# A change to a kernel

A Trainium2 kernel in raw Bass. Each change is traced through the code before it is run; then its result is given, and at the end why.

## The inputs

From the reference program:

~~~python
D_MODEL = 1024
BATCH = 1
SEQ = 512
DEPTH = 2
HEAD_DIM = 64
EPS = 1e-6
N_BRANCH = 3
CONV_WIDTH = D_MODEL
CONV_KERNEL = 31
RET_HEADS = 4
RET_QK_DIM = D_MODEL // RET_HEADS
RET_V_DIM = 2 * RET_QK_DIM
RET_CHUNK = 128
RET_THETA = 10000.0
ATTN_HEADS = D_MODEL // HEAD_DIM
ATTN_KV_HEADS = 4
ATTN_WINDOW = 128
ATTN_BLOCK = 128
ROPE_THETA = 500000.0
ROPE_DIM = HEAD_DIM // 4
IN_SPLITS = (
    2 * CONV_WIDTH,
    CONV_WIDTH,
    RET_HEADS * RET_QK_DIM,
    RET_HEADS * RET_QK_DIM,
    RET_HEADS * RET_V_DIM,
    RET_HEADS * RET_V_DIM,
    ATTN_HEADS * HEAD_DIM,
    ATTN_KV_HEADS * HEAD_DIM,
    ATTN_KV_HEADS * HEAD_DIM,
    ATTN_HEADS * HEAD_DIM,
    N_BRANCH * D_MODEL,
)
IN_WIDTH = sum(IN_SPLITS)
DEPTH_2 = 1
CHUNK = 64
GM_BLOCK = 128
GM_GROUP_DIM = 128
GM_WIDTH = D_MODEL
GM_GROUPS = GM_WIDTH // GM_GROUP_DIM
HG_DK = 128
HG_DV = 128
HG_HEADS = D_MODEL // 128
HG_KWIDTH = HG_HEADS * HG_DK
HG_WIDTH = HG_HEADS * HG_DV
HG_CHUNK = 16
def setup_inputs(seed=0):
    out = dict(first_inputs(seed))
    for name, value in second_inputs(seed + 1).items():
        if name != "x":
            out[name + "_2"] = value
    return out
def setup_inputs(seed=0):
    import zlib
    import numpy as np
    out = dict(_drawn_inputs(seed))
    spreads = {}
    factors = {'conv_b': 3.066,
     'conv_ln_g': 5.144,
     'conv_ln_b': 5.909,
     'q_norm_g': 8.0,
     'k_norm_g': 8.0,
     'attn_sink': 8.0}
    for name, (base, spread) in spreads.items():
        noise = np.random.default_rng([zlib.crc32(name.encode()), seed]).standard_normal(out[name].shape)
        drawn = base * np.exp(spread * noise) if base else spread * noise
        out[name] = __import__('jax').numpy.asarray(drawn.astype(out[name].dtype))
    for name, factor in factors.items():
        out[name] = (out[name] * factor).astype(out[name].dtype)
    return out
~~~

## The kernel

This version passes the check below. Parts that the changes do not touch are left out, as marked.

~~~python
import concourse.bass as bass
from concourse import mybir
from contextlib import ExitStack
P = 128
T = 512
PRIMED = 1
D = 1024
NT = D // P
DEPTH = 2
TAPS = 31
PAD = TAPS // 2
EARLY, EARLY_GLU, EARLY_PIECE = 4, 8, 12
# ... lines 13 to 16 left out
CHUNK16 = 16
SEGMENTS = (16, 32, 64, 128)
FF = 2816
FF_GROUPS = (8, 8, 6)
ALPHA = 2.0 ** 0.25
# ... lines 22 to 30 stand in the diff
N_SLABS = 4 * BLOCK_G + 4 * 22 + 2 + 8 + 2 * 22 + 8 * 3
C_NORM, C_CB, C_CG, C_CLB = 0, 8, 16, 24
C_DW = 32
C_BG = C_DW + 8 * TAPS
C_QG, C_KG = C_BG + 24, C_BG + 25
C_SINK = C_BG + 26
C_RD = C_SINK + 16
NVEC = C_RD + 8
B_LN0, B_IN, B_GM, B_LB, B_OG, B_LN1, B_LN2, B_PLE = 0, 16, 80, 96, 112, 120, 136, 152
NVEC2 = 160
U_SIZE = 14208
U_A, U_B, U_C, U_VT, U_SG, U_T, U_VF, U_DT = 0, 2048, 4096, 6144, 8192, 10240, 12288, 13312
def build(nc, ins, out, xsave):
    f32, f32r, i16, i32 = mybir.dt.float32, mybir.dt.float32r, mybir.dt.int16, mybir.dt.int32
    A = mybir.ActivationFunctionType
    O = mybir.AluOpType
    AX = mybir.AxisListType.X
    ctx = ExitStack()
    with ctx:
        def sb(name, shape, dt=f32):
            return ctx.enter_context(nc.sbuf_tensor(name, shape, dt))
# ... lines 52 to 56 left out
        zhi = sb("zhi", [P, NT, T], f32r)
        zlo = sb("zlo", [P, NT, T], f32r)
# ... lines 59 to 61 left out
        amask = sb("amask", [P, 3 * P])
        ident = sb("ident", [P, P])
# ... lines 64 to 66 left out
        vec = sb("vec", [P, NVEC])
        vec2 = sb("vec2", [P, NVEC2])
        dist = sb("dist", [P, 896], i16)
        sm = sb("sm", [P, 112])
        lbs = sb("lbs", [P, 40])
        U = sb("U", [P, U_SIZE])
        gem = ctx.enter_context(nc.psum_tensor("gem", [P, 4, T], f32))
        xp = ctx.enter_context(nc.psum_tensor("xp", [P, 4, T], f32))
        def tiles(off, n, w=T):
# ... lines 76 to 89 stand in the diff
        DT = U[:, U_DT:U_DT + 896]
        RS = U[:, U_DT:U_DT + T]
        KA = tiles(U_A, 2)
        VTA = tiles(U_VT, 4, 256)
        QR = [U[:, a:a + T] for a in (U_B, U_B + T, U_B + 2 * T, U_B + 3 * T,
# ... lines 95 to 106 stand in the diff
        F1, F2, BC, EB, ENB, E3, QS, KD = (U[:, n * T:(n + 1) * T] for n in range(8))
        KE, QD, VFH, SMK = (U[:, n * T:(n + 1) * T] for n in (8, 9, 10, 13))
        KT, VTK = tiles(11 * T, 4, P), tiles(12 * T, 4, P)
        KES, QDS = (dict(zip(SEGMENTS, [first] + [U[:, n * T:(n + 1) * T] for n in rest]))
                    for first, rest in ((KE, (14, 16, 18)), (QD, (15, 17, 19))))
        SS = tiles(20 * T, 3, P)
        at, DEC, KF, QF = 21 * T, {}, {}, {}
        for w in SEGMENTS:
            DEC[w], KF[w], QF[w] = (U[:, a:a + T // w] for a in range(at, at + 3 * T // w, T // w))
            at += 3 * T // w
        OH, OSQ, HT = (U[:, n * T:(n + 1) * T] for n in (22, 23, 24))
        VG = XC = tiles(0, 8)
        MG2 = PL = tiles(U_C, 8)
        SGB = tiles(U_SG, 4)
        GW = U[:, U_SG + 1024:U_SG + 2048].rearrange("p (a b) -> p a b", a=NT)
        GB = U[:, U_T + 1024:U_T + 2048].rearrange("p (a b) -> p a b", a=NT)
        VNT = tiles(U_VF, 2)
# ... lines 124 to 130 stand in the diff
        raw_in = [sem(f"raw_in{i}") for i in range(2)]
        hi_done, lo_done, slab_done = sem("hi_done"), sem("lo_done"), sem("slab_done")
        evac = [sem(f"evac{b}") for b in range(4)]
        const_in, x_in, x_out, tab_in, vec_in = (sem(n) for n in ("const_in", "x_in", "x_out", "tab_in", "vec_in"))
        x_first = [sem(f"x_first{i}") for i in range(4)]
        gm_in, gb_in, p_in, out_done = (sem(n) for n in ("gm_in", "gb_in", "p_in", "out_done"))
        consts, passed = sem("consts"), sem("passed")
        sq_ready, sq_added, sq_sum, ssq, rstd = (sem(n) for n in ("sq_ready", "sq_added", "sq_sum", "ssq", "rstd"))
        ln_part, ln_mean, ln_cent, ln_rest, ln_off, ln_dsq, ln_var, ln_mul, ln_out = (sem(n) for n in (
            "ln_part", "ln_mean", "ln_cent", "ln_rest", "ln_off", "ln_dsq", "ln_var", "ln_mul", "ln_out"))
        h_ready, z_ready = sem("h_ready"), sem("z_ready")
        layer_done, out_ready = sem("layer_done"), sem("out_ready")
        lg_ready, dt_arg, dt_ready, roped = sem("lg_ready"), sem("dt_arg"), sem("dt_ready"), sem("roped")
        vt_done, vt_ready, score_done, st_ready = (sem(n) for n in ("vt_done", "vt_ready", "score_done", "st_ready"))
        pv_done, o_ready, conv_done = sem("pv_done"), sem("o_ready"), sem("conv_done")
        osum, omean, ocent, osq, ossq, ovar, orstd = (sem(n) for n in (
# ... lines 147 to 155 stand in the diff
        f_ready, lf_ready, scan_done, gap_ready, eb_ready, gap_exp, ke_ready, qd_ready = (sem(n) for n in (
            "f_ready", "lf_ready", "scan_done", "gap_ready", "eb_ready", "gap_exp", "ke_ready", "qd_ready"))
        klev_ready, lev_ready = sem("klev_ready"), sem("lev_ready")
        hg_t, hg_tr, hg_sc, hg_sel, hg_p, hg_up, hg_inter = (sem(n) for n in (
            "hg_t", "hg_tr", "hg_sc", "hg_sel", "hg_p", "hg_up", "hg_inter"))
        hg_osq, hg_var, hg_rstd = sem("hg_osq"), sem("hg_var"), sem("hg_rstd")
        vn_ready, vn_t, vnt_ready, gm_done, gm_read = (sem(n) for n in (
            "vn_ready", "vn_t", "vnt_ready", "gm_done", "gm_read"))
        sg_used = sem("sg_used")
        block = ctx.enter_context(nc.Block())
        def apart(eng):
            eng.sem_inc(passed, 1)
        @block.sync
        def _(sp):
# ... lines 170 to 182 left out
            sp.wait_ge(x_out, 16 * (DEPTH - 1))
        @block.gpsimd
        def _(pool):
# ... lines 186 to 191 left out
            def low(G, k):
                pool.wait_ge(hi_done, G * 4 + (k + 1))
                for h in range(2):
                    c = slice(h * NT * P // 2, (h + 1) * NT * P // 2)
# ... lines 196 to 206 stand in the diff
            pe.wait_ge(consts, 1)
            def gemm(G, k, outs, first=None):
                pe.wait_ge(lo_done, G * 4 + (k + 1))
                for bank, uses, terms in outs:
                    pe.wait_ge(evac[bank], uses + PRIMED)
                    for n, (r, hi, lo) in enumerate(terms):
                        if first is not None:
                            pe.wait_ge(first[0], first[1] + (n + 1))
# ... lines 215 to 219 left out
                        mm = pe.matmul(o, wl, hi, start=False, stop=(n == len(terms) - 1))
                mm.then_inc(slab_done, 1)
# ... lines 222 to 227 left out
            def abreast(G, ks, uses, first, k0=0):
# ... lines 229 to 231 left out
                for r in range(NT):
                    pe.wait_ge(h_ready, first + (r + 1))
                    for k in ks:
# ... lines 235 to 238 left out
                        mm = pe.matmul(o, wl, hhi[:, r, :], start=False, stop=(r == NT - 1))
                        if r == NT - 1:
                            mm.then_inc(slab_done, 1)
            def half(G, k, uses, first=None):
                gemm(G, k, [((2 * k + j) % 4, uses + (2 * k + j) // 4,
                             [(4 * j + r, zhi[:, r, :], zlo[:, r, :]) for r in range(4)]) for j in range(2)], first)
# ... lines 245 to 258 left out
            def layer(L):
# ... lines 260 to 284 left out
                def scores(hd, j):
# ... lines 286 to 291 left out
                    for r in range(2):
                        mm = pe.matmul(xp[:, 2 + j % 2, :], QK[:, 2 + r, j * P:(j + 1) * P], QK[:, r, :],
                                       start=(r == 0), stop=(r == 1))
                    mm.then_inc(score_done, 1)
                def pv(hd, v):
# ... lines 297 to 300 left out
                    for j in range(4):
                        mm = pe.matmul(xp[:, v % 2, :], VT[:, j, v * P:(v + 1) * P], ST[:, j, :],
# ... lines 303 to 323 left out
                def ret_out(G, u, hd):
                    for k in range(4):
                        half(G, k, u, (z_ready, L * 40 + hd * 4 + PRIMED) if k == 0 else None)
# ... lines 327 to 355 left out
                pe.wait_ge(conv_done, L * 4 + 4)
                for v in range(2):
                    pe.wait_ge(evac[2 + v], u + 2 + PRIMED)
                    for tb in range(4):
# ... lines 360 to 466 stand in the diff
                    hslab(G, 2, u)
                    zslab(G, 3, u)
                G, u = g0 + ATT_OUT[0], u0 + ATT_OUT[1]
                zslab(G, 1, u, (z_ready, L * 40 + 16 + PRIMED))
# ... lines 471 to 498 left out
            def head_products(p, G, u, cuts):
                def rows(a, b):
                    for n in range(a, b):
# ... lines 502 to 508 left out
                        mm = pe.matmul(gem[:, k, :], wl, hhi[:, r, :], start=False, stop=(r == NT - 1))
                        if r == NT - 1:
                            mm.then_inc(slab_done, 1)
                def score(bank, keys, queries):
                    for tb in range(4):
                        c = slice(tb * P, (tb + 1) * P)
                        mm = pe.matmul(xp[:, bank, c], keys[:, c], queries[:, c], start=True, stop=True)
# ... lines 516 to 519 left out
                for n, src in enumerate((KES[P], VFH)):
                    for tb in range(4):
                        mm = pe.transpose(xp[:, n, tb * P:(tb + 1) * P], src[:, tb * P:(tb + 1) * P], ident[:, :])
# ... lines 523 to 535 left out
                for tb in range(3):
                    mm = pe.matmul(xp[:, 2, tb * P:(tb + 1) * P], KT[:, tb, :], VTK[:, tb, :], start=True, stop=True)
# ... lines 538 to 630 left out
        def _(act):
# ... lines 632 to 640 left out
            def high(G, k, free=True):
                act.wait_ge(raw_in[k % 2], G * 32 + 16 * (k // 2 + 1))
                if free:
                    act.wait_ge(slab_done, G * 4 + (k - 3) + PRIMED)
                act.activation(whi[:, k % 4, :], raw[:, k % 2, :], A.Copy).then_inc(hi_done, 1)
            def tick(G, k):
                high(G, k + 3)
                act.wait_ge(slab_done, G * 4 + (k + 1) + PRIMED)
            def read(k, dst, func, bias=0.0, scale=1.0, bank=None):
                b = k % 4 if bank is None else bank
                act.activation(dst, gem[:, b, :], func, bias=bias, scale=scale).then_inc(evac[b], 1)
            def log_exp():
                act.preload_act_table_set("natural_log_exp_and_others")
            def inv_sqrt(dst, src, n, eps, count):
                act.activation(dst, src, A.Ln, bias=eps, scale=1.0 / n)
                act.drain()
                act.activation(dst, dst, A.Exp, scale=-0.5).then_inc(count, 1)
            def square(n, i, src):
                if i >= 3:
                    act.wait_ge(sq_added, 5 * n + (i - 2))
                act.activation(TT[:, i % 2 if i else 2, :], src, A.Square).then_inc(sq_ready, 1)
# ... lines 662 to 664 left out
            def shifted_root(n):
                act.wait_ge(ln_off, (0, None, 1, 2)[n] + 1)
                act.activation(DSQ, xp[:, 1, :], A.Square, scale=1.0 / D).then_inc(ln_dsq, 1)
                act.wait_ge(ln_var, (0, None, 1, 2)[n] + 1)
                inv_sqrt(RS, VAR, 1.0, EPS5, rstd)
            def centered(n, i, src):
                act.wait_ge(ln_cent, 8 * n + i + 1)
                square(DEPTH + n, i, src)
            def affine(n, i, src, gcol, count=None):
                act.wait_ge(ln_mul, (0, None, 8, 16)[n] + i + 1)
                act.activation(yr[:, i, :], src, A.Identity, bias=vec2[:, gcol + NT + i:gcol + NT + i + 1],
                               scale=vec2[:, gcol + i:gcol + i + 1]).then_inc(ln_out if count is None else count, 1)
            log_exp()
            high(0, 0, False)
            for i in range(NT):
# ... lines 680 to 692 stand in the diff
                        tick(g0 + (it + GLU[0]), k)
                        if k % 2 == 0:
                            act.wait_ge(evac[k + 1], u0 + (it + GLU[1]) + PRIMED)
                            read(k, SG[:, k // 2, :], A.Sigmoid)
                log_exp()
                act.wait_ge(vec_in, L * 16 + 16)
                act.activation(NEGLG, vec[:, C_RD:C_RD + 8], A.Exp).then_inc(lg_ready, 1)
# ... lines 700 to 717 left out
                def o_read(hd, v):
                    act.wait_ge(pv_done, L * 16 + hd * 4 + (v + 1))
                    act.activation(OT[:, v, :], xp[:, v % 2, :], A.Copy).then_inc(o_ready, 1)
                def gates(G, hd):
                    act.wait_ge(dt_arg, L * 4 + hd + 1)
                    act.activation(DT, DT, A.Exp).then_inc(dt_ready, 1)
# ... lines 724 to 764 left out
                tick(G + 1, 2)
                read(2, VF[:, 0, :], A.Copy)
                act.wait_ge(ovar, L * 4 + 4)
                inv_sqrt(RS, xp[:, 1, :], T, EPS, orstd)
                tick(G + 1, 3)
                read(3, VF[:, 1, :], A.Copy)
                for v in range(2):
                    act.wait_ge(vt_done, L * 18 + 16 + v + 1)
# ... lines 773 to 818 stand in the diff
                    with act.Fori(0, 4) as it:
                        G, u = g0 + (it + ph[0]), u0 + (it + ph[1])
                        for k in range(4):
                            tick(G, k)
                            if k % 2 == 0:
                                act.wait_ge(evac[k + 1], u + PRIMED)
                                read(k, SG[:, k // 2, :], A.Sigmoid, bias=vec[:, bass.ds(it * 2 + (base + k // 2), 1)])
# ... lines 826 to 835 left out
                with act.Fori(0, 2) as it:
                    for k in range(4):
                        tick(g0 + (it + CONV_GATE[0]), k)
                        i = it * 4 + k
                        act.wait_ge(z_ready, L * 40 + 24 + it * 4 + PRIMED)
                        read(k, SG[:, k, :], A.Silu)
                        act.wait_ge(cn, L * 8 + i + 1)
                        act.activation(TT[:, 2 + k % 2, :], TT[:, k % 2, :], A.Silu,
                                       bias=vec[:, bass.ds(i + C_CLB, 1)], scale=vec[:, bass.ds(i + C_CG, 1)])\
                            .then_inc(cs, 1)
                act.preload_act_table(A.Sigmoid)
                act.wait_ge(z_ready, L * 40 + 32 + PRIMED)
# ... lines 848 to 980 left out
            for i in range(NT):
# ... lines 982 to 984 left out
                act.activation(VNT[:, i % 2, :], xp[:, i % 2, :], A.Copy).then_inc(vnt_ready, 1)
# ... lines 986 to 991 left out
            act.wait_ge(z_ready, DEPTH * 40 + 16 + PRIMED)
# ... lines 993 to 999 left out
            act.wait_ge(z_ready, DEPTH * 40 + 24 + PRIMED)
            high(Gp, 3)
            shifted_root(2)
            act.wait_ge(slab_done, Gp * 4 + 1 + PRIMED)
            read(0, PL[:, 0, :], A.Copy)
            high(Gp, 4)
            read(1, PL[:, 1, :], A.Copy)
            affine(2, 0, XC[:, 0, :], B_LN1)
# ... lines 1008 to 1019 stand in the diff
                tick(Gp, k)
                act.wait_ge(sg_used, max(k - 2 - 3, 0) + PRIMED)
                read(k, SGB[:, k % 4, :], A.Sigmoid, bias=col(B_PLE, k - 2))
            m0 = 0
            act.preload_act_table(A.Silu)
            for g, n in enumerate(FF_GROUPS):
                with act.Fori(0, n // 2) as it:
                    for k in range(2, 6):
                        Gf = Gp + (it + (2 + m0 // 4))
                        tick(Gf, k)
                        if k % 2 == 0:
                            act.wait_ge(z_ready, it * 2 + (DEPTH * 40 + 24 + sum(FF_GROUPS[:g])) + PRIMED)
# ... lines 1032 to 1050 left out
        def _(dve):
            tt, ts, stt = dve.tensor_tensor, dve.tensor_scalar, dve.scalar_tensor_tensor
            dve.sem_inc(z_ready, 1)
# ... lines 1054 to 1058 left out
            def split(hi, lo, src, count):
                dve.tensor_copy(hi, src)
                dve.drain()
                tt(lo, src, hi.bitcast(f32), O.subtract).then_inc(count, 1)
# ... lines 1063 to 1066 left out
            def ln_tiles(n, src, make):
                def center(i):
                    stt(src(i), xp[:, 0, :], -2.0 / D, src(i), O.mult, O.add).then_inc(ln_cent, 1)
                for i in range(4):
# ... lines 1071 to 1074 left out
                    elif i > 1:
                        last = tt(TT[:, 3, :], TT[:, 3, :], src(i), O.add)
                last.then_inc(ln_part, 1)
# ... lines 1078 to 1094 left out
                tt(TT[:, 3, :], TT[:, 3, :], src(6), O.add).then_inc(ln_rest, 1)
# ... lines 1096 to 1101 left out
            def ln_shifted(n, src, each=None):
                def shift(i):
                    stt(src(i), xp[:, 1, :], -1.0 / D, src(i), O.mult, O.add)
                m = (0, None, 1, 2)[n]
                dve.wait_ge(ln_dsq, m + 1)
                dve.wait_ge(ssq, DEPTH + n + 1)
# ... lines 1108 to 1126 stand in the diff
            def layer(L):
                g0, u0 = L * LAYER_GROUPS, L * LAYER_USES
                def product(G, k):
                    dve.wait_ge(slab_done, G * 4 + (k + 1) + PRIMED)
                dve.wait_ge(vec_in, L * 16 + 16)
                dve.wait_ge(rstd, L + 1)
                for i in range(NT):
                    stt(TT[:, i % 2, :], XN[:, i, :], vec[:, C_NORM + i:C_NORM + i + 1], RS, O.mult, O.mult)
# ... lines 1135 to 1215 left out
                def center(hd):
                    dve.wait_ge(omean, L * 4 + hd + 1)
                    for v in range(4):
                        stt(OT[:, v, :], xp[:, 0, :], -1.0 / T, OT[:, v, :], O.mult, O.add).then_inc(ocent, 1)
# ... lines 1220 to 1222 left out
                def gated(hd):
                    dve.drain()
                    dve.wait_ge(orstd, L * 4 + hd + 1)
                    for v in range(0, 4, 2):
                        for w in (v, v + 1):
                            tt(OT[:, w, :], OT[:, w, :], RS, O.mult)
                        dve.drain()
                        for w in (v, v + 1):
                            dve.tensor_copy(zhi[:, w, :], OT[:, w, :])
# ... lines 1232 to 1239 stand in the diff
                            tt(yr[:, o, :], gem[:, b, :], yr[:, o, :], O.add).then_inc(evac[b], 1)
                G, u = g0 + QKV0[0], u0 + QKV0[1]
                dve.drain()
                dve.wait_ge(lg_ready, L + 1)
# ... lines 1244 to 1273 left out
                conv(EARLY + 3, HEAD_CUT, TAPS)
                gated(3)
                def square(n):
                    dve.drain()
# ... lines 1278 to 1293 stand in the diff
                    dve.wait_ge(a_rot, L * 10 + n + 1)
# ... lines 1295 to 1350 stand in the diff
                    tt(acc, get(0), get(1), O.add)
                    for i in range(2, NT):
                        dve.drain()
                        last = tt(acc, acc, get(i), O.add)
                    return last
# ... lines 1356 to 1370 left out
                for i in range(1, NT):
                    tt(TT[:, 1 + i % 2, :], y[i], y[i], O.mult)
                    dve.drain()
                    last = tt(TT[:, 0, :], TT[:, 0, :], TT[:, 1 + i % 2, :], O.add)
                last.then_inc(cssq, 1)
# ... lines 1376 to 1467 left out
            def half(t, n):
                return t.rearrange("p (s h) -> p s h", h=2)[:, :, n]
# ... lines 1470 to 1647 left out
def _matmul_layout(m, cols=None):
# ... lines 1649 to 1678 left out
        def ret_out(h):
            put(wr[h].transpose(2, 1, 3, 0, 4))
# ... lines 1681 to 1721 left out
    at = 0
# ... lines 1723 to 1761 left out
    amask = np.zeros((P, 3 * P), f)
# ... lines 1763 to 1789 left out
~~~

## The check

Each version is built for the chip and then run in the instruction-level simulator with its race detector on. The run must end, and the outputs must be finite and agree with the reference within bounds. A version can fail by a data race, a semaphore race, a deadlock, NaN or inf, wrong values, a read of memory that it has not written, or a refusal by the build. The simulator fills memory that was never written with NaN and refuses most reads of bytes that still belong to an earlier tile.

## Change 1, to the kernel above

~~~diff
--- before.py
+++ after.py
@@ -22,9 +22,9 @@
 RMS_EPS = 1e-6
 LN_EPS = 1e-5
 LAYER_GROUPS = 39
-LAYER_USES = 43
+LAYER_USES = 49
 GLU, QKV0, RET, RET3, ATT, ATT_OUT, CONV_GATE, CONV_OUT, RET_GATE, W_OUT = (
-    (0, 0), (4, 4), (6, 6), (18, 21), (21, 25), (25, 29), (29, 33), (31, 35), (35, 39), (37, 41))
+    (0, 0), (4, 4), (6, 6), (18, 21), (21, 25), (25, 35), (29, 39), (31, 41), (35, 45), (37, 47))
 BLOCK_G = DEPTH * LAYER_GROUPS
 BLOCK_U = DEPTH * LAYER_USES
 HG, GM_V, HG_OUT, GM_U, GM_OUT, MIX_OUT, PLE = (0, 8, 10, 14, 16, 20, 22)
@@ -76,14 +76,11 @@
             return U[:, off:off + n * w].rearrange("p (a b) -> p a b", a=n)
         def width(n):
             return 3 * P if n in (1, 2) else 2 * P
-        def scores_of(s, n):
-            first, second = (0, 1) if s < 8 else (2, 3)
-            if n in (0, 3):
-                c = (n // 3) * 2 * P
-                return gem[:, first, c:c + 2 * P]
-            return gem[:, second, 0:3 * P] if n == 1 else xp[:, 2, 0:3 * P]
-        def turned_of(n):
-            return {0: xp[:, 0, 0:2 * P], 3: xp[:, 0, 2 * P:4 * P], 1: xp[:, 1, 0:3 * P], 2: xp[:, 0, 0:3 * P]}[n]
+        BLOCK_SETS = ((0, 3), (1,), (2,))
+        def scores_of(t, hf):
+            return gem[:, hf, :] if t % 2 == 0 else (gem[:, 2, :] if hf == 0 else xp[:, 2, :])
+        def spans(c):
+            return [(n, slice(i * 2 * P, i * 2 * P + width(n))) for i, n in enumerate(BLOCK_SETS[c])]
         QK, OT, ST, SG, TT, VF = (tiles(U_A, 4), tiles(U_B, 4), tiles(U_C, 4), tiles(U_SG, 4),
                                   tiles(U_T, 4), tiles(U_VF, 2))
         VT = tiles(U_VT, 4)
@@ -95,12 +92,11 @@
                                       U_A + 2 * T, U_A + 3 * T, U_C, U_C + T)]
         NORMED = [KA[:, 0, :], KA[:, 1, :]] + QR
         RT = [U[:, a:a + T] for a in (U_C + 2 * T, U_C + 3 * T, U_VT + 2 * T)]
-        BLOCKS = (0, 3, 1, 2)
-        PBS = [{n: U[:, a + c:a + c + width(n)] for n, c in zip(BLOCKS, (0, 2 * P, 4 * P, 7 * P))}
-               for a in (U_T, U_T + 10 * P)]
-        PTA, PTB, PTC = U[:, U_C + 2 * T:U_C + 3 * T], U[:, U_C + 3 * T:U_C + 3 * T + 3 * P], \
-            U[:, U_VT + 2 * T:U_VT + 2 * T + 3 * P]
-        PTS = {0: PTA[:, 0:2 * P], 3: PTA[:, 2 * P:4 * P], 1: PTB, 2: PTC}
+        PB = [[U[:, U_T:U_T + T], U[:, U_T + T:U_T + 2 * T]],
+              [U[:, U_T + 8 * P:U_T + 11 * P], U[:, U_T + 11 * P:U_T + 14 * P]],
+              [U[:, U_T + 14 * P:U_T + 17 * P], U[:, U_T + 17 * P:U_T + 20 * P]]]
+        PT = [U[:, U_C + 2 * T:U_C + 3 * T], U[:, U_C + 3 * T:U_C + 4 * T]]
+        TH = U[:, U_VT + 2 * T:U_VT + 3 * T]
         ZT = [U[:, U_VT + 3 * T:U_VT + 4 * T], U[:, U_VF + T:U_VF + 2 * T]]
         MG, XN = tiles(U_A, 8), tiles(U_C, 8)
         DSQ, VAR = U[:, U_VF:U_VF + T], U[:, U_VF + T:U_VF + 2 * T]
@@ -124,7 +120,9 @@
         GW2 = tiles(U_SG + 1024, 2)
         NEGLG, NSK, DW = sm[:, 0:8], sm[:, 8:24], sm[:, 24:56]
         EPS, EPS5, ONE = sm[:, 56:57], sm[:, 57:58], sm[:, 58:59]
-        MX, NM, RSUM, ES, DEN, REC = (sm[:, c:c + 4] for c in (59, 63, 67, 71, 75, 79))
+        MX, DEN = sm[:, 59:63], sm[:, 63:67]
+        NM, SX, RSUM, ES = ([sm[:, c:c + 4], sm[:, c + 4:c + 8]] for c in (67, 75, 83, 91))
+        REC = [sm[:, c:c + 4] for c in (99, 103, 107)]
         LB, OML, NBF, LBT = lbs[:, 0:8], lbs[:, 8:16], lbs[:, 16:24], lbs[:, 24:40]
         def sem(name):
             return ctx.enter_context(nc.semaphore(name))
@@ -147,9 +145,10 @@
             "osum", "omean", "ocent", "osq", "ossq", "ovar", "orstd"))
         a_sq, a_ssq, a_rs, a_kn, a_rot, a_rope = (sem(n) for n in (
             "a_sq", "a_ssq", "a_rs", "a_kn", "a_rot", "a_rope"))
-        s_done, m_ready, s_read, p_exp, p_ready = (sem(n) for n in (
-            "s_done", "m_ready", "s_read", "p_exp", "p_ready"))
-        t_done, t_ready, ao_done, ao_read = (sem(n) for n in ("t_done", "t_ready", "ao_done", "ao_read"))
+        s_done, m_ready, p_exp, r_ready, p_ready0, p_ready1 = (sem(n) for n in (
+            "s_done", "m_ready", "p_exp", "r_ready", "p_ready0", "p_ready1"))
+        t_done, t_ready, ao_done, ao_read, th_ready = (sem(n) for n in (
+            "t_done", "t_ready", "ao_done", "ao_read", "th_ready"))
         csum, cmean, cssq, cvar, crstd, cn, cs = (sem(n) for n in (
             "csum", "cmean", "cssq", "cvar", "crstd", "cn", "cs"))
         lb_arg, lb_exp, lb_ready = (sem(n) for n in ("lb_arg", "lb_exp", "lb_ready"))
@@ -196,11 +195,34 @@
                     part = pool.tensor_tensor(wlo[:, k % 4, c], raw[:, k % 2, c], whi[:, k % 4, c].bitcast(f32),
                                               O.subtract)
                 part.then_inc(lo_done, 1)
-            with pool.Fori(0, N_SLABS // 4) as G:
-                for k in range(4):
-                    low(G, k)
-            for k in range(N_SLABS % 4):
-                low(N_SLABS // 4, k)
+            def probabilities(L, t):
+                c = t % 3
+                pool.wait_ge(r_ready, L * 16 + t // 3 * 2 + c)
+                for hf in range(2):
+                    last = pool.tensor_scalar(PB[c][hf], PB[c][hf], REC[c][:, hf:hf + 1], None, O.mult)
+                last.then_inc(p_ready1, 1)
+            def lows(a, b):
+                while a % 4 and a < b:
+                    low(a // 4, a % 4)
+                    a += 1
+                if a // 4 < b // 4:
+                    with pool.Fori(a // 4, b // 4) as G:
+                        for k in range(4):
+                            low(G, k)
+                for n in range(max(a, b // 4 * 4), b):
+                    low(n // 4, n % 4)
+            at = 0
+            for L in range(DEPTH):
+                first = (L * LAYER_GROUPS + ATT[0]) * 4 + 11
+                lows(at, first)
+                for p in range(9):
+                    if p:
+                        probabilities(L, 3 * p - 1)
+                    if p < 8:
+                        low((first + p) // 4, (first + p) % 4)
+                        probabilities(L, 3 * p + 1)
+                at = first + 8
+            lows(at, N_SLABS)
         @block.tensor
         def _(pe):
             pe.sem_inc(slab_done, 1)
@@ -360,107 +382,112 @@
                         mm = pe.transpose(xp[:, 2 + v, tb * P:(tb + 1) * P],
                                           VF[:, v, tb * P:(tb + 1) * P], ident[:, :])
                     mm.then_inc(vt_done, 1)
-                ret_out(G + 2, u + 2, 3)
                 def a_norm(n):
                     pe.wait_ge(a_sq, L * 10 + n + 1)
                     pe.matmul(xp[:, 0, :], blk64[:, :], RT[0], start=True, stop=True).then_inc(a_ssq, 1)
                 def a_turn(n):
                     pe.wait_ge(a_kn, L * 10 + n + 1)
                     pe.matmul(xp[:, 1, :], rot[:, :], NORMED[n], start=True, stop=True).then_inc(a_rot, 1)
+                half(G + 2, 0, u + 2, (z_ready, L * 40 + 12 + PRIMED))
+                a_norm(0)
+                half(G + 2, 1, u + 2)
+                a_turn(0)
+                a_norm(1)
+                half(G + 2, 2, u + 2)
+                a_turn(1)
+                half(G + 2, 3, u + 2)
                 G, u = g0 + ATT[0], u0 + ATT[1]
                 hslab(G, 0, u)
-                a_norm(0)
                 for k in range(1, 8):
                     hslab(G, k, u)
-                    a_turn(k - 1)
-                    a_norm(k)
+                    if k > 1:
+                        a_turn(k)
+                    a_norm(k + 1)
                 def gate_rows(a, b):
                     for n in range(a, b):
                         j, r = n // NT, n % NT
                         k = 8 + j
-                        bank = (2 + j % 2) if j < 4 else j % 2
                         if r == 0:
                             pe.wait_ge(lo_done, G * 4 + (k + 1))
-                            pe.wait_ge(evac[bank], u + (2 + j % 4 // 2) + PRIMED)
-                        if n == 32:
-                            pe.wait_ge(s_read, L * 64 + 32)
+                            pe.wait_ge(evac[3], u + 2 + j + PRIMED)
                         wh, wl = (w[:, k % 4, r * P:(r + 1) * P] for w in (whi, wlo))
-                        o = gem[:, bank, :]
+                        o = gem[:, 3, :]
                         pe.matmul(o, wh, hhi[:, r, :], start=(r == 0), stop=False)
                         pe.matmul(o, wh, hlo[:, r, :], start=False, stop=False)
                         mm = pe.matmul(o, wl, hhi[:, r, :], start=False, stop=(r == NT - 1))
                         if r == NT - 1:
                             mm.then_inc(slab_done, 1)
-                def qk(s):
-                    pr, m, hf = s // 8, s // 2 % 4, s % 2
-                    rows = slice(hf * 64, hf * 64 + 64)
-                    pe.wait_ge(a_rope, L * 10 + (3 + pr * 4 + m))
-                    if s == 0:
+                def qk(t):
+                    p, c = t // 3, t % 3
+                    pr = p // 4
+                    pe.wait_ge(a_rope, L * 10 + 3 + p)
+                    if t == 0:
+                        pe.wait_ge(evac[0], u + 2 + PRIMED)
+                        pe.wait_ge(evac[1], u + 2 + PRIMED)
+                    elif t == 1:
+                        pe.wait_ge(evac[2], u + 2 + PRIMED)
                         pe.wait_ge(vt_ready, L * 18 + 18 + PRIMED)
-                    if s % 8 == 0:
-                        pe.wait_ge(evac[2 * pr], u + (2 + 2 * pr) + PRIMED)
-                        pe.wait_ge(evac[2 * pr + 1], u + (2 + 2 * pr) + PRIMED)
-                    for i, n in enumerate(BLOCKS):
-                        if s:
-                            pe.wait_ge(s_read, L * 64 + ((s - 1) * 4 + max(i + 1, 2)))
+                    else:
+                        pe.wait_ge(p_exp, L * 24 + (t - 1))
+                    for n, cols in spans(c):
                         lo, hi = max(n - 1, 0), min(n + 2, 4)
-                        pe.matmul(scores_of(s, n), QR[pr * 4 + m][rows, n * P:(n + 1) * P],
-                                  KA[rows, pr, lo * P:hi * P], start=True, stop=True).then_inc(s_done, 1)
-                def turn_p(s, blocks):
-                    for n in blocks:
-                        for c in range(width(n) // P):
-                            mm = pe.transpose(turned_of(n)[:, c * P:(c + 1) * P],
-                                              PBS[s % 2][n][:, c * P:(c + 1) * P], ident[:, :])
-                    mm.then_inc(t_done, 1)
-                def turn_first(s):
-                    pe.wait_ge(p_ready, L * 16 + (s + 1))
-                    if s:
-                        pe.wait_ge(t_ready, L * 48 + s * 3)
+                        for hf in range(2):
+                            rows = slice(hf * 64, hf * 64 + 64)
+                            mm = pe.matmul(scores_of(t, hf)[:, cols], QR[p][rows, n * P:(n + 1) * P],
+                                           KA[rows, pr, lo * P:hi * P], start=True, stop=True)
+                    mm.then_inc(s_done, 1)
+                def turn_p(t):
+                    c = t % 3
+                    if c == 0:
+                        pe.wait_ge(p_ready0, L * 8 + t // 3 + 1)
                     else:
+                        pe.wait_ge(p_ready1, L * 16 + t // 3 * 2 + c)
+                    if t == 0:
                         pe.wait_ge(a_rope, L * 10 + 10)
-                    turn_p(s, (0, 3))
-                    turn_p(s, (1,))
-                def turn_last(s):
-                    pe.wait_ge(t_ready, L * 48 + (s * 3 + 1))
-                    turn_p(s, (2,))
-                def a_pv(s):
-                    pr, hf = s // 8, s % 2
-                    if s:
-                        pe.wait_ge(ao_read, L * 16 + s)
-                    for i, n in enumerate(BLOCKS):
-                        if i != 1:
-                            pe.wait_ge(t_ready, L * 48 + (s * 3 + max(i, 1)))
+                    for hf in range(2):
+                        if t:
+                            pe.wait_ge(t_ready, L * 48 + (t - 1) * 2 + hf + 1)
+                        for b in range(4 if c == 0 else 3):
+                            cols = slice(b * P, (b + 1) * P)
+                            mm = pe.transpose(xp[:, hf, cols], PB[c][hf][:, cols], ident[:, :])
+                        mm.then_inc(t_done, 1)
+                def a_pv(t):
+                    p, c = t // 3, t % 3
+                    pr = p // 4
+                    if c == 0 and p:
+                        pe.wait_ge(ao_read, L * 8 + p)
+                    pe.wait_ge(t_ready, L * 48 + t * 2 + 2)
+                    for n, cols in spans(c):
                         lo, hi = max(n - 1, 0), min(n + 2, 4)
                         for j in range(lo, hi):
-                            c = (j - lo) * P
-                            mm = pe.matmul(xp[hf * 64:hf * 64 + 64, 3, n * P:(n + 1) * P],
-                                           VTA[:, j, pr * P + hf * 64:pr * P + hf * 64 + 64], PTS[n][:, c:c + P],
-                                           start=(j == lo), stop=(j == hi - 1))
+                            at = cols.start + (j - lo) * P
+                            for hf in range(2):
+                                d = slice(hf * 64, hf * 64 + 64)
+                                mm = pe.matmul(xp[d, 3, n * P:(n + 1) * P],
+                                               VTA[:, j, pr * P + hf * 64:pr * P + hf * 64 + 64], PT[hf][:, at:at + P],
+                                               start=(j == lo), stop=(j == hi - 1))
                     mm.then_inc(ao_done, 1)
-                for s in range(16):
-                    if s >= 2:
-                        turn_first(s - 2)
-                        gate_rows(4 * s, 4 * s + 2)
-                        turn_last(s - 2)
-                        qk(s)
-                        a_pv(s - 2)
-                        gate_rows(4 * s + 2, 4 * s + 4)
-                    else:
-                        qk(s)
-                        if s == 0:
-                            gate_rows(0, 2)
-                        a_turn(7 + s)
-                        a_norm(8 + s)
-                        gate_rows(2 if s == 0 else 4, 4 if s == 0 else 8)
-                        if s == 1:
-                            a_turn(9)
-                turn_first(14)
-                turn_last(14)
+                for t in range(24):
+                    p, c = t // 3, t % 3
+                    if t >= 3:
+                        turn_p(t - 3)
+                    gate_rows(p * NT + (0, 3, 6)[c], p * NT + (0, 5, 8)[c])
+                    qk(t)
+                    if t == 0:
+                        a_turn(8)
+                        a_norm(9)
+                    elif t == 1:
+                        a_turn(9)
+                    if t >= 3:
+                        a_pv(t - 3)
+                    gate_rows(p * NT + (0, 5, 8)[c], p * NT + (3, 6, 8)[c])
+                turn_p(21)
+                a_pv(21)
+                turn_p(22)
                 hslab(g0 + ATT_OUT[0], 0, u0 + ATT_OUT[1])
-                a_pv(14)
-                turn_first(15)
-                turn_last(15)
-                a_pv(15)
+                a_pv(22)
+                turn_p(23)
+                a_pv(23)
                 def branch_out(G, u, first=None):
                     hslab(G, 0, u)
                     zslab(G, 1, u, first)
@@ -680,13 +707,13 @@
                 if i % 2 == 0:
                     act.wait_ge(x_first[i // 2], 16)
                 square(0, i, XN[:, i, :])
-                if i == 3:
-                    high(0, 1, False)
-            high(0, 2, False)
+            high(0, 1, False)
             def layer(L):
                 g0, u0 = L * LAYER_GROUPS, L * LAYER_USES
                 act.wait_ge(consts, 6)
                 norm_root(L, EPS)
+                if L == 0:
+                    high(0, 2, False)
                 act.preload_act_table(A.Sigmoid)
                 with act.Fori(0, 4) as it:
                     for k in range(4):
@@ -773,46 +800,57 @@
                     act.activation(VTA[:, :, v * P:(v + 1) * P],
                                    xp[:, 2 + v, :].rearrange("p (a b) -> p a b", a=4), A.Copy)\
                         .then_inc(vt_ready, 1)
-                for k in range(4):
-                    high(G + 2, k + 3)
                 def a_inv(n):
                     act.wait_ge(a_ssq, L * 10 + n + 1)
                     inv_sqrt(RS, xp[:, 0, :], 64, EPS, a_rs)
+                high(G + 2, 3)
+                a_inv(0)
+                high(G + 2, 4)
+                high(G + 2, 5)
+                a_inv(1)
+                high(G + 2, 6)
                 act.wait_ge(z_ready, L * 40 + 16 + PRIMED)
                 G, u = g0 + ATT[0], u0 + ATT[1]
                 for k in range(8):
                     tick(G, k)
                     read(k, QR[k], A.Copy)
-                    a_inv(k)
-                def gate_tile(j):
-                    act.preload_act_table(A.Silu)
-                    tick(G, 8 + j)
-                    if j >= 4:
-                        act.wait_ge(ao_read, L * 16 + (2 * (j - 4) + 2))
-                    read(8 + j, SG[:, j % 4, :], A.Silu, bank=(2 + j % 2) if j < 4 else j % 2)
-                    log_exp()
-                def exps(s):
-                    c = C_SINK + s // 8 * 8 + s // 2 % 4 + s % 2 * 4
-                    act.wait_ge(m_ready, L * 16 + (s + 1))
-                    if s >= 2:
-                        act.wait_ge(t_done, L * 48 + ((s - 2) * 3 + 3))
-                    for n in BLOCKS:
-                        act.activation(PBS[s % 2][n], scores_of(s, n), A.Exp, bias=NM[:, n:n + 1], scale=0.125,
-                                       accum_out=RSUM[:, n:n + 1]).then_inc(s_read, 1)
-                    act.activation(ES, NM, A.Exp, bias=vec[:, c:c + 1]).then_inc(p_exp, 1)
-                def turned_p(s):
-                    for i, (dst, src) in enumerate(((PTA, xp[:, 0, :]), (PTB, turned_of(1)), (PTC, turned_of(2)))):
-                        act.wait_ge(t_done, L * 48 + (s * 3 + i + 1))
-                        act.activation(dst, src, A.Copy).then_inc(t_ready, 1)
-                for s in range(18):
-                    if s >= 2:
-                        turned_p(s - 2)
-                        if s % 2 == 0:
-                            gate_tile(s // 2 - 1)
-                    if s < 16:
-                        exps(s)
-                    if s < 2:
-                        a_inv(8 + s)
+                    if k:
+                        a_inv(k + 1)
+                def turned_p(t):
+                    if t:
+                        act.wait_ge(ao_done, L * 24 + t)
+                    w = 4 * P if t % 3 == 0 else 3 * P
+                    for hf in range(2):
+                        act.wait_ge(t_done, L * 48 + t * 2 + hf + 1)
+                        act.activation(PT[hf][:, 0:w], xp[:, hf, 0:w], A.Copy).then_inc(t_ready, 1)
+                def exps(t):
+                    c, i = t % 3, t % 2
+                    k = len(BLOCK_SETS[c])
+                    act.wait_ge(m_ready, L * 24 + (t + 1))
+                    for hf in range(2):
+                        for b, (n, cols) in enumerate(spans(c)):
+                            x = hf * k + b
+                            act.activation(PB[c][hf][:, cols], scores_of(t, hf)[:, cols], A.Exp, bias=NM[i][:, x:x + 1],
+                                           scale=0.125, accum_out=RSUM[i][:, x:x + 1])
+                    act.activation(ES[i][:, 0:2 * k], SX[i][:, 0:2 * k], A.Exp).then_inc(p_exp, 1)
+                for t in range(26):
+                    if t >= 3:
+                        turned_p(t - 3)
+                    if t < 24:
+                        exps(t)
+                    if t == 0:
+                        a_inv(9)
+                    if t % 3 == 1 and t < 24:
+                        high(G, 8 + t // 3 + 3)
+                    if t == 1:
+                        act.preload_act_table_set("exp_and_others")
+                    if t % 3 == 2 and t < 24:
+                        act.wait_ge(slab_done, G * 4 + (8 + t // 3 + 1) + PRIMED)
+                        act.activation(TH, gem[:, 3, :], A.Tanh, scale=0.5).then_inc(th_ready, 1)
+                    if t == 23:
+                        for b in range(3):
+                            act.sem_inc(evac[b], 8)
+                turned_p(23)
                 act.wait_ge(z_ready, L * 40 + 24 + PRIMED)
                 act.dma_start(XN, xsave[L] if L else ins["x"]).then_inc(x_in, 16)
                 def gate_ticks(ph, base):
@@ -1008,12 +1046,11 @@
             read(2, PL[:, 2, :], A.Copy)
             affine(2, 1, XC[:, 1, :], B_LN1)
             read(3, PL[:, 3, :], A.Copy)
-            for i in range(2, 5):
-                affine(2, i, XC[:, i, :], B_LN1)
+            affine(2, 2, XC[:, 2, :], B_LN1)
             act.wait_ge(slab_done, Gp * 4 + 2 + PRIMED)
             for j in (2, 3, 0, 1):
                 read(j, PL[:, 4 + j, :], A.Copy)
-            for i in range(5, NT):
+            for i in range(3, NT):
                 affine(2, i, XC[:, i, :], B_LN1)
             act.preload_act_table(A.Sigmoid)
             for k in range(2, 10):
@@ -1108,19 +1145,17 @@
                 stt(VAR, xp[:, 2, :], 1.0 / D, DSQ, O.mult, O.subtract).then_inc(ln_var, 1)
                 shift(0)
                 shift(1)
-                shift(2)
-                shift(3)
                 dve.drain()
                 dve.wait_ge(rstd, DEPTH + n + 1)
                 for i in range(NT + 1):
                     if i < NT:
                         tt(src(i), src(i), RS, O.mult).then_inc(ln_mul, 1)
-                    if i < 4:
-                        shift(4 + i)
+                    if i < 6:
+                        shift(2 + i)
                     if each and i:
                         dve.wait_ge(ln_out, (0, None, 8)[n] + i)
                         each(i - 1)
-                    elif i < 4:
+                    elif i < 6:
                         dve.drain()
             for i in range(1, 7):
                 add_square(0, i)
@@ -1232,8 +1267,8 @@
                         dve.drain()
                         for w in (v, v + 1):
                             tt(zlo[:, w, :], OT[:, w, :], zhi[:, w, :].bitcast(f32), O.subtract).then_inc(z_ready, 1)
-                def add_out(G, u):
-                    for k in range(4):
+                def add_out(G, u, ks=range(4)):
+                    for k in ks:
                         product(G, k)
                         for j in range(2):
                             b, o = (2 * k + j) % 4, 2 * k + j
@@ -1278,16 +1313,11 @@
                     if n >= 2:
                         dve.wait_ge(evac[(n - 2) % 4], u + ((n - 2) // 4 + 1) + PRIMED)
                     tt(RT[0], NORMED[n], NORMED[n], O.mult).then_inc(a_sq, 1)
-                dve.wait_ge(evac[0], u + 2 + PRIMED)
-                dve.wait_ge(evac[1], u + 2 + PRIMED)
-                apart(dve)
-                square(0)
-                add_out(G + 2, u + 2)
                 def a_norm_rope(n):
                     x, gcol = NORMED[n], C_KG if n < 2 else C_QG
                     dve.wait_ge(a_rs, L * 10 + n + 1)
                     stt(x, x, vec[:, gcol:gcol + 1], RS, O.mult, O.mult).then_inc(a_kn, 1)
-                    if n < 9:
+                    if n not in (1, 9):
                         square(n + 1)
                     dve.drain()
                     tt(RT[1], x, tab[:, 0, :], O.mult)
@@ -1295,56 +1325,79 @@
                     tt(RT[2], xp[:, 1, :], tab[:, 1, :], O.mult)
                     dve.drain()
                     tt(x, RT[1], RT[2], O.add).then_inc(a_rope, 1)
-                dve.drain()
+                dve.wait_ge(evac[0], u + 2 + PRIMED)
+                dve.wait_ge(evac[1], u + 2 + PRIMED)
                 dve.wait_ge(tab_in, L * 32 + 32)
+                apart(dve)
+                square(0)
+                for k in range(4):
+                    add_out(G + 2, u + 2, (k,))
+                    if k in (1, 2):
+                        a_norm_rope(k - 1)
+                ts(NSK, vec[:, C_SINK:C_SINK + 16], -1.0, None, O.mult)
                 G, u = g0 + ATT[0], u0 + ATT[1]
-                ts(NSK, vec[:, C_SINK:C_SINK + 16], -1.0, None, O.mult)
-                for n in range(7):
+                square(2)
+                for n in range(2, 8):
                     a_norm_rope(n)
-                def maxes(s):
-                    c = s // 8 * 8 + s // 2 % 4 + s % 2 * 4
-                    for i, n in enumerate(BLOCKS):
-                        lo = P if n == 0 else 0
-                        dve.wait_ge(s_done, L * 64 + (s * 4 + max(i + 1, 2)))
-                        apart(dve)
-                        x = scores_of(s, n)
-                        dve.tensor_tensor_reduce(x, x, amask[:, lo:lo + width(n)], 1.0, -3e38,
-                                                 O.add, O.max, MX[:, n:n + 1])
-                    dve.drain()
-                    ts(NM, MX, -0.125, NSK[:, c:c + 1], O.mult, O.min).then_inc(m_ready, 1)
-                def normalise(s):
-                    dve.wait_ge(p_exp, L * 16 + (s + 1))
-                    tt(DEN, RSUM, ES, O.add)
-                    dve.drain()
-                    dve.reciprocal(REC, DEN)
-                    dve.drain()
-                    for n in BLOCKS:
-                        x = PBS[s % 2][n]
-                        last = ts(x, x, REC[:, n:n + 1], None, O.mult)
-                    last.then_inc(p_ready, 1)
-                def head_out(s):
-                    pr, m, hf = s // 8, s // 2 % 4, s % 2
-                    dve.wait_ge(ao_done, L * 16 + (s + 1))
-                    if hf == 0:
-                        dve.wait_ge(evac[(2 - 2 * pr) + m % 2], u + (3 + m // 2) + PRIMED)
-                    rows = slice(hf * 64, hf * 64 + 64)
-                    z = ZT[m % 2]
-                    tt(z[rows, :], xp[rows, 3, :], SG[rows, m, :], O.mult).then_inc(ao_read, 1)
-                    if hf:
-                        dve.drain()
-                        split(zhi[:, pr * 4 + m, :], zlo[:, pr * 4 + m, :], z, z_ready)
-                for s in range(16):
-                    maxes(s)
-                    if s == 0:
-                        a_norm_rope(7)
-                    elif s == 1:
+                def per_head(tile, p, k):
+                    at = p // 4 * 8 + p % 4
+                    return tile[:, at:at + 5:4][:, :, None].to_broadcast([P, 2, k])
+                def maxes(t):
+                    p, c, i = t // 3, t % 3, t % 2
+                    k = len(BLOCK_SETS[c])
+                    dve.wait_ge(s_done, L * 24 + (t + 1))
+                    for hf in range(2):
+                        for b, (n, cols) in enumerate(spans(c)):
+                            lo = P if n == 0 else 0
+                            apart(dve)
+                            x = scores_of(t, hf)[:, cols]
+                            dve.tensor_tensor_reduce(x, x, amask[:, lo:lo + width(n)], 1.0, -3e38,
+                                                     O.add, O.max, MX[:, hf * k + b:hf * k + b + 1])
+                    dve.drain()
+                    nm, sx = (x[i][:, 0:2 * k].rearrange("p (h b) -> p h b", h=2) for x in (NM, SX))
+                    stt(nm, MX[:, 0:2 * k].rearrange("p (h b) -> p h b", h=2), -0.125, per_head(NSK, p, k), O.mult, O.min)
+                    dve.drain()
+                    tt(sx, nm, per_head(NSK, p, k), O.subtract).then_inc(m_ready, 1)
+                def normalise(t):
+                    c, i = t % 3, t % 2
+                    w = 2 * len(BLOCK_SETS[c])
+                    dve.wait_ge(p_exp, L * 24 + (t + 1))
+                    tt(DEN[:, 0:w], RSUM[i][:, 0:w], ES[i][:, 0:w], O.add)
+                    dve.drain()
+                    rec = dve.reciprocal(REC[c][:, 0:w], DEN[:, 0:w])
+                    if c:
+                        rec.then_inc(r_ready, 1)
+                        return
+                    dve.drain()
+                    for hf in range(2):
+                        for b, (n, cols) in enumerate(spans(0)):
+                            x = PB[0][hf][:, cols]
+                            last = ts(x, x, REC[0][:, hf * 2 + b:hf * 2 + b + 1], None, O.mult)
+                    last.then_inc(p_ready0, 1)
+                def gate(p):
+                    dve.wait_ge(th_ready, L * 8 + (p + 1))
+                    stt(SG[:, p % 4, :], TH, 1.0, gem[:, 3, :], O.add, O.mult).then_inc(evac[3], 1)
+                def head_out(p):
+                    dve.wait_ge(ao_done, L * 24 + (3 * p + 3))
+                    z = ZT[p % 2]
+                    stt(z, xp[:, 3, :], 0.5, SG[:, p % 4, :], O.mult, O.mult).then_inc(ao_read, 1)
+                    dve.drain()
+                    split(zhi[:, p, :], zlo[:, p, :], z, z_ready)
+                for t in range(24):
+                    maxes(t)
+                    if t == 0:
                         a_norm_rope(8)
+                    elif t == 1:
                         a_norm_rope(9)
-                    else:
-                        head_out(s - 2)
-                    normalise(s)
-                head_out(14)
-                head_out(15)
+                    if t:
+                        normalise(t - 1)
+                    if t % 3 == 0 and t:
+                        gate(t // 3 - 1)
+                    if t % 3 == 2 and t > 2:
+                        head_out(t // 3 - 1)
+                normalise(23)
+                gate(7)
+                head_out(7)
                 dve.drain()
                 y = [cv[:, i, PAD:PAD + T] for i in range(NT)]
                 def sum8(get, acc):
~~~

### Trace

1. The hunks in order.
 - LAYER_USES goes from 43 to 49, with later use offsets +6.
 - Score layout: `scores_of(t, hf)`, `spans`, `PB`, `PT`, `TH`; `sm` slots NM, SX, RSUM, ES, REC.
 - Semaphores: s_read and p_ready go; r_ready, p_ready0, p_ready1, th_ready come.
 - Pool: `probabilities` between `low` calls.
 - PE: `half`/`a_norm`/`a_turn` interleave, gates on gem bank 3, `qk`, `turn_p`, `a_pv` over 24 steps.
 - ACT: start order, `a_inv`, `exps`, `turned_p`, tanh, evac increments.
 - PLE affine order and the ln_shifted shifts.
 - DVE: attention rewritten.

2. Use counts. ATT is (21,25), with 16 slabs. The first 8 give each bank two uses, so u+2. The gates add 8 to bank 3, reaching u+10. ACT adds 8 to banks 0, 1, 2 at t=23. ATT_OUT is u0+35=25+10, and LAYER_USES is 47+2=49. The counts agree. `gate_rows` waits evac[3] at u+2+j, which needs j gates read.

3. Does `act.sem_inc(evac[b], 8)` run early? hslab(ATT_OUT,0) writes gem bank 0 at evac[0] = u+10. The increment follows exps(23) in issue order on ACT. Bank 0/1 scores belong to even t; t=22 is the last. Bank 2 and xp 2 belong to odd t, and t=23 reads gem 2. A sequencer increment may precede completion of the engine instruction. At t=23, exps(23) waited m_ready 24, and `tick`-like wait slab_done G*4+16 and the Tanh follow. For bank 0, exps(22) completed before? PE's `hslab(...,0)` comes after turn_p(22), which waits p_ready1 for t=22, which needs r_ready and hence p_exp 23. So bank 0 is safe in PE order. Bank 2 is first written by a later slab, after turn_p(23) and a_pv(23), which need t=23's p_exp 24. The Trainium skill page on PSUM warns that a trailing sequencer increment is no completion signal, yet here p_exp carries the order.

4. evac as semaphore race: the nearest other increments of evac[0..2] before this one are the ACT reads of k=0..7 and DVE add_out. DVE waits `evac[(n-2)%4]` for n up to 9, value u+1 for n up to 5 and u+2 from 6. qk(0), qk(1) wait u+2. All are reached before t=23. The ACT increment of 8 takes u+2 to u+10 in one step. It closes.

5. PE start. half(G+2,0) waits z_ready. a_norm(0) needs a_sq from `square(0)`, which follows evac[0], evac[1] at u+2 for RET3. xp bank 0 is free? xp 0 was read by ACT for RS via orstd before. In the printed order DVE runs gated(3), which waits orstd 4, then square(0), so xp 0 was read. a_turn(0) writes xp 1, earlier holding ossq/var read through `inv_sqrt(RS, xp[:, 1, :]...)`, also before orstd. RS was read by gated(3) before square(0) in DVE order; ACT writes RS in a_inv(0) after a_ssq, which follows a_sq of square(0). DVE tt RS multiplies are followed by drains. It closes.

6. ACT `high(G+2,3..6)` against a_inv. high(G+2,4) waits slab_done (G+2)*4+1, given by half 0. high 5 needs half 1, issued before a_turn(0). a_inv(1) needs a_norm(1), after a_turn(0), needing a_kn 1. DVE reaches a_norm_rope(0) after add_out k=1, which needs half 1 (lo_done for slab 1, high done earlier). half 2 needs lo of slab 2, also high already. half 3 needs high(3), placed first. Banks: half k=2 reuses banks 0,1 and needs add_out k=0; half 3 needs k=1. The order runs.

7. a_norm(n+1) overwrites xp 0: a_norm(1) waits a_sq 2, which square(1) posts. For n=0, square(1) comes after a_rs wait 1, so xp 0 was read. n=1 skips square, then square(2) follows. a_turn(1) overwrites xp 1 read by DVE rope(0): a_kn 2 comes from DVE after rope(0)'s tt and drain. RT[0] rewrite at square(n+1) follows a_rs n+1, so the matmul read it. Is NORMED[1] = KA 1 ready at square(1)? square(0..1) depend on evac[0], evac[1] of the QKV copy, as before. square(n) has dve.drain first.

8. PE hslab loop: k=1 gives a_norm(2); k=2 gives a_turn(2), a_norm(3); k=7 gives a_turn(7), a_norm(8). ACT: k=0 no inv; k=1 a_inv(2); k=7 a_inv(8). DVE rope(7) calls square(8), which waits evac[(6)%4] at u+2. rope(8) calls square(9). PE t=0: qk(0), a_turn(8), a_norm(9); t=1: a_turn(9). ACT: t=0 exps(0) then a_inv(9). DVE: maxes(0), rope(8), maxes(1), rope(9). Does rope(8) square(9) come after a_rs 9 = a_inv(8), done. Good. RS is written by a_inv(9) after a_ssq 10, after a_sq 10, after rope(8)'s stt in DVE order. square(9)'s own drain precedes it.

9. qk(0) waits a_rope 3: K tiles and Q0. t=1 waits vt_ready, since xp 2 is the VT bank: ok. t=2 waits p_exp 1 for gem 0, 1. Can t=1's xp 2 clash with t=0? Different banks. a_rope for p: 3+p, QR[7] is 10. qk(t) overwrites after exps(t-2), whose p_exp instruction is last of in-order ACT. p_exp ≥ t-1 means exps(t-2) complete. It closes. Two hf matmuls occupy rows 0-63 and 64-127, so different row tiles, and they write different banks (gem 0/1; gem 2/xp 2). The row-tile bank rule holds. But block n=3 hf 0 after n=0 hf 1: bank 0 then bank 1, alternating, same row tile per bank. Good.

10. `a_pv` contracts 128 rows with two column tiles on separate partitions of xp 3. Each start/stop group, j sequence interleaved between hf 0 and 1: quadrants 0-1 and 2-3 differ, so first_mm of one leaves the other's bits. Within a quadrant, groups are sequential. Good. VTA at U_VT has size 1024.

11. Memory. PB: U_T=10240 to 10240+2560=12800. U_VF=12288: VF 0 spans 12288..12800, ZT[1] is 12800..13312. The old PBS ended at U_T+20P too, so VF 0 is covered. PT: U_C+1024..+2048 equals RT[0], RT[1]; TH = RT[2]. PB[0] is TT 0, 1. Who last reads VF 0? vt_done transposes, before vt_ready and QR reads. PB[2][0] at 12032..12416 is written at t=2 on ACT. ACT itself waited vt_done. DSQ is elsewhere. RS is U_DT: separate.
 - TH is written first at t=2's tanh, which waits slab_done of gate 0. RT[2] is read by rope(9) on DVE at t=1. PE order: gate_rows for t=2 finishes slab j=0; before it qk(2) waits p_exp 1 and a_rope 5. ACT exps(2) waits m_ready 3, which DVE posts after maxes(2), after rope(9), and tt RT[2] read is followed by drains. TH write follows exps(2) on ACT. Closed.
 - PT writes at turned_p(0) follow t_done, with turn_p(0) waiting a_rope 10. Closed.
 - TH rewritten at t=5: DVE's gate(0) at t=3 is before maxes(5) and m_ready 6. Closed. SG p%4 fine: head_out(p-4) earlier in DVE order, with drains between.

12. PB[c] reuse. exps(t) writes PB[c] read by turn_p(t-3); ACT does turned_p(t-3) with t_done 2(t-3)+2 first. NM[i], SX[i] rewritten by maxes(t) while exps(t-2) might read: maxes(t) waits s_done t+1, PE's qk(t) waited p_exp t-1, exps(t-2) done. RSUM[i], ES[i] rewritten by exps(t) while normalise(t-2) reads: m_ready t+1 posted in maxes(t), after normalise(t-2) at iteration t-1. Reads in DVE order plus drains. MX rewritten: after previous stt, drained. DEN: written in normalise(t) after reciprocal(t-1): maxes drain between. Column sums: MX 59..62, DEN 63..66, NM 67..74, SX 75..82, RSUM 83..90, ES 91..98, REC 99..110; sm has 112.

13. REC[c] rewritten at normalise(t) while Pool reads REC[c] for t-3? exps(t) needed t_done for t-3, which needed p_ready1 for t-3. That closes. ACT writes PB at t while Pool: same chain. r_ready index for t=1: 0+1=1; t=2: 2; t=4: 3. p_ready1 equal. PE waits agree.

14. Pool order. `first` is slab 11 of ATT, i.e. slab (8+3). Before it lows run to slab 10. p=0: low(first), prob(1). p=1: prob(2), low(first+1), prob(4). ACT `high(G,8+t//3+3)` at t=1,4,...,22: slabs 11..18. tick(G,7) highs slab 10. high(11) waits slab_done G*4+8+1: gate slab 0's done!

15. high(G,k) waits slab_done G*4+(k-3)+1: with k=11, G*4+9 raw counts; PRIMED=1, so completion of slabs 0..7, i.e. slab 7. Gate slab 8 needs slab_done 8 + k-3 rule: k=11 shares slot 3 with slab 7. Done. t=4: high(12) needs slab 8 done, by PE at t=2. PE at t=2 completes gate 0 after qk(2), needing exps(0); fine. t=22: high(18) needs slab 14, gate 6, finished at t=20. Pool: prob(3p+1) follows low(first+p) whose high is at t=3p+1 after exps(3p+1). prob(3p-1), t=2 at p=1, precedes low(12), high at ACT t=4 after turned_p(1) and exps(4). turned_p(1) needs prob(1). Good. PE turn_p(2) at t=5 needs prob(2): ok. gate_rows slab j at t=3j: waits lo_done slab 8+j; low of slab 11 given at p=0, so gate 3 at t=9 has it. Next, slab first+7=18 is high at t=22. Slab 16 (ATT_OUT 0) at the end needs low(16), p=5. Fine.
 - After attention, old code continued with high(…+3) from tick(G,15), reaching slab 18. Same.
 - Low of layer 1 `first` = (39+21)*4+11=251; at = (21*4+11)+8=103. lows(103,251): 103 done, then G from 26 to 62, then n from max(104,248)..251. `max(a, b//4*4)` fine. N_SLABS end works.
 - Fori bounds on registers: `low(G,k)` affine in G. raw parity k%2 uses k = a%4: fine. The raw release by lo_done is unseen on SP.

16. ACT and DVE step check for deadlock. PE t=3: turn_p(0) waits p_ready0 1 from normalise(0) at DVE t=1. t_ready for hf waits (t-1)*2+hf+1. turned_p(t) waits ao_done t: PE a_pv(t-1) precedes turn_p(t). PE at t=4: turn_p(1) needs prob(1): DVE normalise(1) at iteration 2, after maxes(2), qk(2) at PE t=2. ok. PE t=5: turn_p(2), normalise(2) at DVE t=3, needs maxes(3), qk(3) at PE t=3 waits p_exp 2. ok. End: a_pv(21) waits ao_read 7: head_out(6) at DVE t=23 after gate; ao_done 21 from a_pv(20) at PE t=23. DVE t=23 maxes(23) needs qk(23), issued before a_pv(20). ok. Mid: a_pv(3) at t=6 waits ao_read 1, head_out(0) at DVE t=5 after maxes(5), waits ao_done 3, from a_pv(2) at PE t=5. ok.
 - gate_rows at t=3: rows 8..8 none first, then 8..11, waits evac[3] u+3: gate(0) at DVE t=3, after maxes(3), qk(3). th_ready from ACT t=2. normalise(2) waits p_exp 3. ok.

17. Gate maths: (tanh(x/2)+1)*x, times 0.5 is silu. `stt` there has one PSUM tensor and TH in SBUF. Head_out: xp 3 and SG. Legal. Collision of gem 3: ACT tanh then DVE, PE next after evac. ES: exp(SX) = exp(nm - nsk) = exp(nm + sink). Correct. The min against NSK: fine. The per_head slice `at:at+5:4` gives columns at, at+4, matching hf*4. The last p=7: at=11, slice 11:16:4, inside 16. x.start quadrants equal. NSK is written by ts before square(2): drains intervene.

18. Table sets: log_exp at start; at t=1 exp_and_others, which holds exp and tanh per the Trainium skill's ScalarE page. a_inv(9) with Ln is at t=0, before. Later code preloads Sigmoid or others; the ATT_OUT region's next function is bounded by left-out lines. `gate_ticks` uses Sigmoid; conv sections previously began after log_exp() as well and any Sigmoid preload between the attention loop and the ATT_OUT gates is in left-out lines. Ln elsewhere would get its own compiler-placed load.

19. The ln_shifted change: shift(0), shift(1), drain, then i=0: mul 0, shift 2, drain; i=1: mul 1, shift 3; i=5: mul 5, shift 7; i=6: mul 6, no drain; shift(7) at i=5 is followed by a drain as i<6. With `each`, i=0 goes to elif and drains; for i≥1 only `each(i-1)` runs after a wait on ln_out, no visible drain. mul(2) at i=2 reads shift(2) written at i=0, drained. mul(3) at i=3 reads shift(3) at i=1; the wait on ln_out 1 does not imply it, though ln_out at i=2 waits ln_mul 2, issued before shift 3. At i=3's mul, waits done so far reach ln_out 2, from ln_mul 2 (mul(1)), issued before shift(3). The old form had shift 4+i, four tiles ahead: mul(4) reads shift(4), from i=0, with ln_out waits up to 3, i.e. mul(2) complete, later than shift(4). So the distance shrank from four to two.

20. Is shift(3) proved complete in that path? Order: mul1, shift3, wait ln_out(1), each(0), mul2, shift4, wait ln_out(2), each(1), mul3. ln_out 2 proves mul1, issued immediately before shift3. Unless each contains a drain, nothing covers shift3. `each` for n=0 and n=2 is defined in left-out lines; a split-shaped callback, as `split` prints `dve.drain()` between hi and lo, would close it: each(0) drains after shift3. An h-tile callback must produce hhi and hlo with such a drain, so this most likely closes. For n=3 no `each` is possible, and the drain at every i<6 closes it.

21. PLE affine order: reads 2..3, affine(2), then the slab wait and reads, then affine 3..7. ln_mul values unchanged. XC affine(2,i) waits ln_mul only. No cyclic wait: DVE waits ln_out i and ACT's wait on slab_done Gp*4+2+PRIMED needs slab 1, whose PE inputs are hhi and hlo tiles, highs done. The start: `high(0,1)` after all squares; square i≥3 waits sq_added only. high(0,2) after norm_root: the PE sum that rstd needs waits for no slab. Fine.

22. In-place softmax inputs: maxes writes score+mask back to PSUM on DVE, then exps reads after m_ready, whose producer follows a drain. PB write by ACT then DVE/Pool scale: r_ready follows p_exp. Pool reads only SBUF: legal. PE reads PB[0] after p_ready0's last ts; earlier ts complete in DVE order. Pool's p_ready1 sits on the hf=1 op while hf=0 precedes; each core handles its own partitions in order, and completion needs all eight.

23. Weighing. No cycle, count mismatch or overlap emerged. The riskiest new access is mul(3) reading shift(3) in ln_shifted with `each`, resting on a left-out callback's drain; next is the bulk evac increment, ordered by p_exp through turn_p. The forecast is a pass, with a race as the leading residual.

Verdict before the run: it passes the check (chance of passing: 77 in 100).

### Result

The version failed with a data race.

~~~text
RaceCondition: Single-core race (core 0)
READ(U) without proper synchronization with prior op WRITE(U) which is DVE instruction #847, but this READ is only synchronized with DVE instructions through #846.
Prior Instruction I-14795 : DVE TensorScalarPtr wait:S[th_ready]>=8 out=[dt.float32@U_set+9728:[[14208, 128], [1, 512]]] in=[dt.float32@U_set+7168:[[14208, 128], [1, 512]], 1, dt.float32@gem_set+1536:[[2048, 128], [1, 512]]] op0=AluOpType.add reverse0=False op1=AluOpType.mult reverse1=False apply_transpose=False is_tensor_scalar_addr=False is_scalar_tensor_tensor=True is_tensor_tensor_scan=False negate_second_output=False  update:S[evac3]++1
Current Instruction I-14797 : DVE TensorScalarPtr wait:S[ao_done]>=24 out=[dt.float32@U_set+12800:[[14208, 128], [1, 512]]] in=[dt.float32@xp_set+1536:[[2048, 128], [1, 512]], 0.5, dt.float32@U_set+9728:[[14208, 128], [1, 512]]] op0=AluOpType.mult reverse0=False op1=AluOpType.mult reverse1=False apply_transpose=False is_tensor_scalar_addr=False is_scalar_tensor_tensor=True is_tensor_tensor_scan=False negate_second_output=False  update:S[ao_read]++1
~~~

## Trying a fix

The message pairs two DVE instructions. I-14795 is `gate(7)`: it waits for `th_ready` 8, reads `TH` at 7168 and gem bank 3, and writes `SG[:, 3, :]` at 8192+3*512 = 9728. I-14797 is the first `stt` of `head_out(7)`: it waits for `ao_done` 24 and reads 9728. Inside the loop, `gate(p)` runs at t = 3p+3 and `head_out(p)` at t = 3p+5, so the drains of two `maxes` calls part them. The tail added by the change puts the last pair back to back. The wait on `ao_done` follows PE's work, not this DVE write. A repair has to complete the write before the read. One drain between the two calls does so only where needed; the loop's pairs already have theirs.

~~~diff
--- before.py
+++ after.py
@@ -1398,4 +1398,5 @@
                 normalise(23)
                 gate(7)
+                dve.drain()
                 head_out(7)
                 dve.drain()
~~~

The drain completes the write at 9728 before `head_out(7)` reads it, in both layers. It adds no count or storage, and everything it awaits is earlier on DVE, so it brings no cycle. The residual is a fault that the first one hid: `ln_shifted` with `each` has `shift(3)` only two turns before its multiply, and its callback is left out. That callback likely goes through `split`, which drains. Value bounds for the tanh gate remain unproved too. Chance of passing: 83 in 100.

The patched version passed the check.

The run confirms that the drain cures the fault: the detector accepts the pair, and the patch changes no count or buffer. The pass was in the simulator, and the patched version was not run on a chip. All that is given up is `head_out(7)` starting before `gate(7)` has finished. The forecast's "likely goes through `split`" guesses at a left-out callback, but the patch does not rest on it.

## Why change 1 failed

The rule is that program order on one engine does not make a write visible to the next read. The Trainium skill's VectorE page calls a same-engine read-after-write unsafe without a wait, and measured stale reads for other shapes. Its PSUM page says that a drain waits for the engine to go fully idle.

Before the change ACT wrote SG, and `head_out` waited on `evac`, which ACT's read raised. That wait is gone.

On a chip, `a_pv(23)` comes well after the Tanh that starts `gate(7)`, so a late write is possible but likely rare. Chip harm is unclear.

The trace in hindsight. Step 17 was the miss. It closed "Head_out: xp 3 and SG" with "Legal", checking operands but not who last wrote SG. Step 16 placed gates and head outputs inside the loop but did not follow the order of the tail.

Step 12 said that a `maxes` drain separates each DEN reuse. That fails for `normalise(22)` and `normalise(23)`: `maxes(23)` precedes both. The drains inside `head_out(6)` separate them.

Step 11 said that DSQ is elsewhere. DSQ is `U[:, U_VF:U_VF + T]`, columns 12288 to 12800, and both tiles of `PB[2]` overlap it. Its printed uses are in the layer-norm code, not in the attention code, and the message does not name it. Step 14 ended by saying that `high(11)` needs gate slab 0; step 15 corrected that to slab 7.

Steps 11 and 15 put the end of gate slab 0 after `qk(2)`. At t=2 the first `gate_rows` call does rows 6 and 7 and ends that slab before `qk(2)`, which waits for `a_rope` 3, not the 5 of step 11. The reuse of TH still holds, because the Tanh follows `exps(2)` on ACT and that waits for `m_ready` 3.

Step 5 said that ACT read xp 0 for RS. The printed `inv_sqrt(RS, xp[:, 1, :], T, EPS, orstd)` reads xp 1, and `center` on DVE reads xp 0.

Steps 19, 20 and 23 put the main residual on `shift(3)` and `mul(3)` in `ln_shifted`. The patched version has those lines unchanged and the check accepts them. Step 23 did name a race as the leading residual, but at the wrong place.

To carry over. When a change moves a buffer's writer onto the engine that reads it, check each write-to-read pair for a drain or a wait that depends on the write. Include the calls after the loop, where drains that other loop work supplied are absent.
